# A change to a kernel

A Trainium2 kernel in Tile for eight cores. Each change is traced through the code before it is run; then its result is given, and at the end why.

## The inputs

From the reference program:

~~~python
D_MODEL = 1024
BATCH = 1
SEQ = 512
DEPTH = 1
PLE_DIM = 256
EPS = 1e-6
NEG_INF = -1e30
N_Q_HEADS = 8
N_KV_HEADS = 2
HEAD_DIM = 64
Q_PER_KV = N_Q_HEADS // N_KV_HEADS
WINDOW = 128
BLOCK = 128
LRU_WIDTH = D_MODEL
LRU_BLOCKS = 8
LRU_BLOCK_DIM = LRU_WIDTH // LRU_BLOCKS
CONV_WIDTH = 4
LRU_C = 8.0
PEER_HEADS = 8
PEER_KEYS = 128
PEER_N_EXPERTS = PEER_KEYS * PEER_KEYS
PEER_QDIM = 256
PEER_HALF = PEER_QDIM // 2
PEER_TOPK = 16
PEER_CHUNK = 128
Q_W = N_Q_HEADS * HEAD_DIM
KV_W = N_KV_HEADS * HEAD_DIM
SPLIT_POINTS = (Q_W, Q_W + KV_W, Q_W + 2 * KV_W, Q_W + 2 * KV_W + LRU_WIDTH,
                Q_W + 2 * KV_W + 2 * LRU_WIDTH, Q_W + 2 * KV_W + 2 * LRU_WIDTH + D_MODEL)
IN_WIDTH = Q_W + 2 * KV_W + 2 * LRU_WIDTH + 2 * D_MODEL
kernel_name = "hybrid_swa_rglru_peer_block"
_drawn_inputs = setup_float32
def setup_float32(seed: int = 0) -> dict:
    key = jax.random.key(0)
    ks = jax.random.split(key, 32)
    L, D = DEPTH, D_MODEL
    nrm = lambda k, shape, s: jax.random.normal(k, shape, jnp.float32) * s
    a0 = jax.random.uniform(ks[10], (L, LRU_WIDTH), jnp.float32, 0.9, 0.999)
    return {
        "x": nrm(ks[0], (BATCH, SEQ, D), 1.0),
        "p": nrm(ks[1], (L, BATCH, SEQ, PLE_DIM), 1.0),
        "norm_mix_g": 1.0 + nrm(ks[2], (L, D), 0.02),
        "w_in": nrm(ks[3], (L, D, IN_WIDTH), D ** -0.5),
        "attn_sink": nrm(ks[4], (L, N_Q_HEADS), 0.5),
        "conv_w": nrm(ks[5], (L, CONV_WIDTH, LRU_WIDTH), CONV_WIDTH ** -0.5),
        "conv_b": nrm(ks[6], (L, LRU_WIDTH), 0.02),
        "lru_wa": nrm(ks[7], (L, LRU_BLOCKS, LRU_BLOCK_DIM, LRU_BLOCK_DIM), LRU_BLOCK_DIM ** -0.5),
        "lru_ba": nrm(ks[8], (L, LRU_WIDTH), 0.02),
        "lru_wx": nrm(ks[9], (L, LRU_BLOCKS, LRU_BLOCK_DIM, LRU_BLOCK_DIM), LRU_BLOCK_DIM ** -0.5),
        "lru_bx": nrm(ks[11], (L, LRU_WIDTH), 0.02),
        "lru_lambda": jnp.log(a0) - jnp.log1p(-a0),
        "w_up_attn": nrm(ks[12], (L, Q_W, D), Q_W ** -0.5),
        "w_up_lru": nrm(ks[13], (L, LRU_WIDTH, D), LRU_WIDTH ** -0.5),
        "w_o": nrm(ks[14], (L, D, D), D ** -0.5),
        "norm_ffn_g": 1.0 + nrm(ks[15], (L, D), 0.02),
        "peer_wq": nrm(ks[16], (L, D, PEER_HEADS * PEER_QDIM), D ** -0.5),
        "peer_k1": nrm(ks[17], (L, PEER_KEYS, PEER_HALF), PEER_HALF ** -0.5),
        "peer_k2": nrm(ks[18], (L, PEER_KEYS, PEER_HALF), PEER_HALF ** -0.5),
        "peer_u": nrm(ks[19], (L, PEER_N_EXPERTS, D), D ** -0.5),
        "peer_v": nrm(ks[20], (L, PEER_N_EXPERTS, D), PEER_HEADS ** -0.5),
        "norm_ple_g": 1.0 + nrm(ks[21], (L, D), 0.02),
        "ple_w_gate": nrm(ks[22], (L, D, D), D ** -0.5),
        "ple_w_proj": nrm(ks[23], (L, PLE_DIM, D), PLE_DIM ** -0.5),
        "final_g": 1.0 + nrm(ks[24], (D,), 0.02),
    }
def setup_float32(seed=0):
    import zlib
    import numpy as np
    out = dict(_drawn_inputs(seed))
    spreads = {}
    factors = {'norm_mix_g': 3.489,
     'attn_sink': 29.846,
     'lru_ba': 8.0,
     'lru_bx': 8.0,
     'norm_ple_g': 64.0,
     'final_g': 8.143,
     'conv_b': 3.363,
     'norm_ffn_g': 8.0}
    for name, (base, spread) in spreads.items():
        noise = np.random.default_rng([zlib.crc32(name.encode()), seed]).standard_normal(out[name].shape)
        drawn = base * np.exp(spread * noise) if base else spread * noise
        out[name] = __import__('jax').numpy.asarray(drawn.astype(out[name].dtype))
    for name, factor in factors.items():
        out[name] = (out[name] * factor).astype(out[name].dtype)
    return out
def setup_inputs():
    return {k: jnp.asarray(v).astype(jnp.bfloat16) for k, v in setup_float32(0).items()}
~~~

## The kernel

This version passes the check below.

~~~python
import ml_dtypes
import numpy as np
import concourse.bass as bass
import concourse.tile as tile
from concourse import mybir
F32 = mybir.dt.float32
BF16 = mybir.dt.bfloat16
I32 = mybir.dt.int32
AF = mybir.ActivationFunctionType
OP = mybir.AluOpType
AX = mybir.AxisListType
ALL = ("core_a", "core_b", "hbm")
EPS = 1e-6
UNB = 11
ON_ACT = (0, 1, 3, 6, 8, 10, 11, 12, 13, 14, 15)
MS = ((range(0, 6), range(6, 8)), (range(0, 4), range(4, 7), range(7, 8)))
YI = ((0, 1), (2, 3, 4))
def input_shard_spec():
    return {
        "p": (None, None, ALL, None),
        "attn_sink": (None, ALL),
        "conv_w": (None, None, ALL),
        "conv_b": (None, ALL),
        "lru_wa": (None, ALL, None, None),
        "lru_ba": (None, ALL),
        "lru_wx": (None, ALL, None, None),
        "lru_bx": (None, ALL),
        "lru_lambda": (None, ALL),
        "peer_wq": (None, None, ALL),
        "peer_u": (None, ALL, None),
        "peer_v": (None, ALL, None),
    }
def kernel(tc: tile.TileContext, ins: dict, outs: list) -> None:
    nc = tc.nc
    out = outs[0]
    V, S, G, T, SY = nc.vector, nc.scalar, nc.gpsimd, nc.tensor, nc.sync
    x = ins["x"]
    NA = [16, 8, 5, 4, 3]
    codes = []
    for a in range(5):
        codes += [a * 16 + b for b in range(NA[a])]
    for a in range(5, 8):
        codes += [a * 16, a * 16 + 1]
    for a in range(8, 16):
        codes += [a * 16]
    NC = len(codes)
    tab = np.zeros((128, 128 + 16 + NC), np.float32)
    tab[:, 0:128] = np.arange(128)[None, :]
    tab[:, 128:144] = np.arange(16)[None, :]
    tab[:, 144:] = np.array(codes, np.float32)[None, :]
    tab_d = nc.inline_tensor(tab.astype(ml_dtypes.bfloat16), name="ctab")
    dist = (np.arange(128)[:, None] + 128 - np.arange(256)[None, :]).astype(np.float32)
    slopes = 2.0 ** (-np.arange(1, 9, dtype=np.float32))
    nb = np.where((dist >= 0) & (dist < 128), -dist * slopes[:, None, None], -1e30).reshape(8 * 128, 256)
    nb_d = nc.inline_tensor(nb.astype(ml_dtypes.bfloat16), name="nbt")
    from contextlib import ExitStack
    with ExitStack() as es:
        cp = es.enter_context(tc.sbuf_pool(name="const", bufs=1))
        rx = es.enter_context(tc.sbuf_pool(name="recv", bufs=1))
        wp = es.enter_context(tc.sbuf_pool(name="weights", bufs=1))
        ea = es.enter_context(ExitStack())
        wk = ea.enter_context(tc.sbuf_pool(name="workA", bufs=1))
        psA = es.enter_context(tc.psum_pool(name="psA", bufs=4))
        psT = es.enter_context(tc.psum_pool(name="psT", bufs=2))
        psB = es.enter_context(tc.psum_pool(name="psB", bufs=1))
        r_gate = rx.tile([128, 8, 128], BF16, name="r_gate")
        r_rec = rx.tile([128, 8, 64], BF16, name="r_rec")
        r_att = rx.tile([64, 8, 64], BF16, name="r_att")
        r_xn = [rx.tile([128, 8, 256], BF16, name=f"r_xn{i}") for i in range(2)]
        r_idx = rx.tile([128, 3, 64], BF16, name="r_idx")
        r_w = [rx.tile([128, 8, 512], BF16, name=f"r_w{i}") for i in range(2)]
        r_y = [rx.tile([128, 8, 32 * len(g)], BF16, name=f"r_y{i}") for i, g in enumerate(MS[0] + MS[1])]
        r_out = r_xn
        shared = [r_gate, r_rec, r_att, *r_xn, r_idx, *r_w, *r_y]
        es.enter_context(tc.manual_schedule(engines={mybir.EngineType.PE, mybir.EngineType.Activation,
                                                     mybir.EngineType.DVE, mybir.EngineType.SP}))
        xn_ = wk.tile([128, 4, 1024], BF16, name="xnat", tag="wo0")
        for i in range(4):
            SY.dma_start(out=xn_[:, i, :], in_=x[0, 128 * i:128 * i + 128, :])
        g1n = cp.tile([8, 128], BF16, name="g1n")
        S.dma_start(out=g1n[:], in_=ins["norm_mix_g"][0, :].rearrange("(k p) -> k p", p=128))
        lam = cp.tile([128, 1], BF16, name="lam")
        S.dma_start(out=lam[:], in_=ins["lru_lambda"][:].rearrange("o p -> p o"), allow_slow_non_contiguous=True)
        pid_s = nc.sync.partition_id()
        pid_g = nc.gpsimd.partition_id()
        wz = wk.tile([128, 512], BF16, name="wz", tag="lih")
        V.memset(wz[:], 0.0)
        ones_b = cp.tile([128, 128], BF16, name="ones_b")
        V.memset(ones_b[:], 1.0)
        idb = cp.tile([128, 128], BF16, name="idb")
        G.affine_select(out=idb[:], in_=ones_b[:], pattern=[[-1, 128]], compare_op=OP.is_equal, fill=0.0, base=0,
                        channel_multiplier=1)
        epst = cp.tile([128, 1], F32, name="epst")
        V.memset(epst[:], EPS)
        negt = cp.tile([128, 128], BF16, name="negt")
        V.memset(negt[:], -1e30)
        vecA = cp.tile([7, 128], BF16, name="vecA")
        G.dma_start(out=vecA[0:4, :], in_=ins["conv_w"][0])
        for i, nm in enumerate(["conv_b", "lru_ba", "lru_bx"]):
            G.dma_start(out=vecA[4 + i:5 + i, :], in_=ins[nm][0:1, :])
        nbias = cp.tile([128, 256], BF16, name="nbias")
        G.dma_start(out=nbias[:], in_=nb_d[bass.ds(pid_g * 128, 128), :])
        sink = cp.tile([128, 1], BF16, name="sink")
        G.dma_start(out=sink[:], in_=ins["attn_sink"][0:1, :].partition_broadcast(128))
        vecB = cp.tile([24, 128], BF16, name="vecB")
        for i, nm in enumerate(["norm_ffn_g", "norm_ple_g"]):
            G.dma_start(out=vecB[8 * i:8 * i + 8, :], in_=ins[nm][0, :].rearrange("(k p) -> k p", p=128))
        G.dma_start(out=vecB[16:24, :], in_=ins["final_g"][:].rearrange("(k p) -> k p", p=128))
        ctab = cp.tile([128, 144 + NC], BF16, name="ctab_s")
        G.dma_start(out=ctab[:], in_=tab_d[:, :])
        wsl = wk.tile([128, 8, 704], BF16, name="wsl")
        win = ins["w_in"][0].rearrange("(k p) n -> p k n", p=128)
        kvo = (pid_s // 4) * 64
        SY.dma_start(out=wsl[:, :, 0:128], in_=win[:, :, bass.ds(pid_s * 128 + 768, 128)])
        SY.dma_start(out=wsl[:, :, 128:192], in_=win[:, :, bass.ds(pid_s * 64, 64)])
        SY.dma_start(out=wsl[:, :, 192:256], in_=win[:, :, bass.ds(kvo + 512, 64)])
        wax = cp.tile([128, 2, 128], BF16, name="wax")
        SY.dma_start(out=wax[:, 0, :], in_=ins["lru_wa"][0, 0])
        SY.dma_start(out=wax[:, 1, :], in_=ins["lru_wx"][0, 0])
        SY.dma_start(out=wsl[:, :, 384:448], in_=win[:, :, bass.ds(kvo + 640, 64)])
        SY.dma_start(out=wsl[:, :, 256:384], in_=win[:, :, bass.ds(pid_s * 128 + 1792, 128)])
        SY.dma_start(out=wsl[:, :, 448:576], in_=win[:, :, bass.ds(pid_s * 128 + 2816, 128)])
        SY.dma_start(out=wsl[:, :, 576:704], in_=win[:, :, bass.ds(pid_s * 128 + 3840, 128)])
        xown = cp.tile([64, 1024], BF16, name="xown")
        SY.dma_start(out=xown[:], in_=x[0, bass.ds(pid_s * 64, 64), :])
        kk_n = cp.tile([128, 2, 128], BF16, name="kk_n")
        SY.dma_start(out=kk_n[:, 0, :], in_=ins["peer_k1"][0])
        SY.dma_start(out=kk_n[:, 1, :], in_=ins["peer_k2"][0])
        pown = cp.tile([64, 256], BF16, name="pown")
        SY.dma_start(out=pown[:], in_=ins["p"][0, 0])
        un = []
        unp = ea.enter_context(tc.sbuf_pool(name="unp", bufs=UNB - 3))
        wq = wp.tile([128, 8, 256], BF16, name="wq")
        for e in range(16):
            if e < UNB:
                t = unp.tile([128, 1024], BF16, name="un")
            else:
                t = wp.tile([128, 1024], BF16, name=f"unl{e}")
            un.append(t)
        def load_un(e):
            SY.dma_start(out=un[e][:], in_=ins["peer_u"][0, 128 * e:128 * e + 128, :])
        for e in range(2):
            load_un(e)
        wupl = wk.tile([128, 8, 1024], BF16, name="wupl")
        SY.dma_start(out=wupl[:], in_=ins["w_up_lru"][0].rearrange("(k p) n -> p k n", p=128))
        wupa = wk.tile([128, 4, 1024], BF16, name="wupa")
        SY.dma_start(out=wupa[:], in_=ins["w_up_attn"][0].rearrange("(k p) n -> p k n", p=128))
        cc = es.enter_context(tc.collective(replica_groups=[list(range(8))],
                                            shared_outs=[t[:] for t in shared], sems=18))
        sm = cc.sems
        A2A = "R p S f -> S p R f"
        wrm = psB.tile([128, 512], F32, name="wrm", tag="b0")
        for i in range(10):
            T.matmul(wrm[:], ones_b[:], wz[:], start=True, stop=True)
        S.preload_act_table(AF.Sqrt)
        g1p = psT.tile([128, 8], BF16, name="g1p", tag="tp")
        T.transpose(g1p[:], g1n[:], idb[0:8, 0:8])
        for i in range(4):
            T.matmul(wrm[:], ones_b[:], wz[:], start=True, stop=True)
        ssum = wk.tile([128, 4], F32, name="ssum")
        sqa = wk.tile([128, 1024], BF16, name="sqa", tag="av")
        sqv = wk.tile([128, 1024], BF16, name="sqv", tag="tt")
        def sq_act(i, sl, j):
            S.activation(sqa[:, sl], xn_[:, i, sl], AF.Square, accum_out=ssum[:, j:j + 1])
        full = slice(0, 1024)
        def sq_dve(i, sl, j):
            V.scalar_tensor_tensor(sqv[:, sl], xn_[:, i, sl], 1.0, xn_[:, i, sl], OP.mult, OP.mult,
                                   accum_out=ssum[:, j:j + 1])
        sq_act(0, full, 0)
        sq_dve(1, full, 1)
        g1 = cp.tile([128, 8], F32, name="g1")
        V.tensor_copy(g1[:], g1p[:])
        sq_act(2, full, 2)
        sq_dve(3, full, 3)
        xhi = wk.tile([128, 8, 512], BF16, name="xhi", tag="xhi")
        xlo = wk.tile([128, 8, 512], BF16, name="xlo", tag="wo1")
        def flip(k):
            pool, tg_ = (psA, "mm") if k % 2 else (psT, "tp")
            tp = pool.tile([128, 512], BF16, name="xtp", tag=tg_)
            for i in range(4):
                T.transpose(tp[:, 128 * i:128 * i + 128], xn_[:, i, 128 * k:128 * k + 128], idb[:])
            S.activation(xhi[:, k, :], tp[:], AF.Copy, scale=g1[:, k:k + 1])
            V.scalar_tensor_tensor(xlo[:, k, :], tp[:], g1[:, k:k + 1], xhi[:, k, :], OP.mult, OP.subtract)
        def pmm(ps, c0, m, part, k, first, last):
            T.matmul(ps[:], wsl[:, k, c0:c0 + m], part[:, k, :], start=first, stop=last)
        rstd = wk.tile([128, 4], F32, name="rstd")
        rsh = wk.tile([128, 4], BF16, name="rsh")
        rsl = wk.tile([128, 4], F32, name="rsl")
        dgh = wk.tile([128, 4, 128], BF16, name="dgh")
        dgl = wk.tile([128, 4, 128], BF16, name="dgl")
        ps_lx = psA.tile([128, 512], F32, name="ps_lx", tag="mm")
        ps_qk = psA.tile([128, 512], F32, name="ps_qk", tag="mm")
        flip(0)
        flip(1)
        flip(2)
        S.activation(rstd[:], ssum[:], AF.Sqrt, scale=1.0 / 1024, bias=epst[:])
        V.reciprocal(rstd[:], rstd[:])
        V.tensor_copy(rsh[:], rstd[:])
        V.tensor_tensor(rsl[:], rstd[:], rsh[:], OP.subtract)
        for i in range(4):
            G.tensor_scalar(dgh[:, i, :], idb[:], rstd[:, i:i + 1], None, OP.mult)
            G.tensor_scalar(dgl[:, i, :], idb[:], rsl[:, i:i + 1], None, OP.mult)
        hb = cp.tile([128, 2], F32, name="hb")
        for k in range(8):
            pmm(ps_lx, 0, 128, xhi, k, k == 0, False)
            if k == 7:
                prb = psA.tile([128, 512], F32, name="prb", tag="mm")
                for i in range(4):
                    T.matmul(prb[:, 128 * i:128 * i + 128], ones_b[:], dgh[:, i, :], start=True, stop=False)
                    T.matmul(prb[:, 128 * i:128 * i + 128], ones_b[:], dgl[:, i, :], start=False, stop=True)
                rbc = wk.tile([128, 512], F32, name="rbc")
                S.copy(rbc[:], prb[:])
            if k >= 1:
                pmm(ps_lx, 0, 128, xlo, k - 1, False, False)
            if k + 3 < 8:
                flip(k + 3)
            if k == 5:
                vpA = psA.tile([128, 7], BF16, name="vpA", tag="mm")
                T.transpose(vpA[:], vecA[:], idb[0:7, 0:7])
                vA = cp.tile([128, 7], F32, name="vA")
                V.tensor_copy(vA[:], vpA[:])
        pmm(ps_lx, 0, 128, xlo, 7, False, True)
        wo = [wk.tile([128, 4, 1024], BF16, name=f"wo{hf}", tag=f"wo{hf}") for hf in range(2)]
        for hf in range(2):
            SY.dma_start(out=wo[hf][:], in_=ins["w_o"][0, 512 * hf:512 * hf + 512, :].rearrange("(k p) n -> p k n", p=128))
        HV = [slice(0, 256), slice(256, 512)]
        li = wk.tile([128, 512], F32, name="li", tag="li")
        lih = wk.tile([128, 512], BF16, name="lih", tag="lih")
        lil = wk.tile([128, 512], BF16, name="lil")
        lx = wk.tile([128, 512], F32, name="lx", tag="ex")
        for h in range(2):
            V.tensor_tensor(lx[:, HV[h]], ps_lx[:, HV[h]], rbc[:, HV[h]], OP.mult)
            S.activation(li[:, HV[h]], lx[:, HV[h]], AF.Identity, scale=vA[:, 3:4], bias=vA[:, 4:5])
        hc = cp.tile([128, 1], F32, name="hc")
        nhc = cp.tile([128, 1], F32, name="nhc")
        S.activation(hc[:], lam[:], AF.Softplus, scale=-1.0)
        S.preload_act_table(AF.Exp)
        def conv(h):
            for tap in (2, 1, 0):
                d = 3 - tap
                a, b = (d if h == 0 else 256), HV[h].stop
                V.scalar_tensor_tensor(li[:, a:b], lx[:, a - d:b - d], vA[:, tap:tap + 1], li[:, a:b], OP.mult, OP.add)
        def conv_b(h):
            V.tensor_copy(lih[:, HV[h]], li[:, HV[h]])
            V.tensor_tensor(lil[:, HV[h]], li[:, HV[h]], lih[:, HV[h]], OP.subtract)
        ps_r = psA.tile([128, 512], F32, name="ps_r", tag="mm")
        ps_i = psA.tile([128, 512], F32, name="ps_i", tag="mm")
        def rgates(h):
            for j, ps in enumerate((ps_r, ps_i)):
                T.matmul(ps[:, HV[h]], wax[:, j, :], lih[:, HV[h]], start=True, stop=False)
                T.matmul(ps[:, HV[h]], wax[:, j, :], lil[:, HV[h]], start=False, stop=True)
        rt = wk.tile([128, 512], F32, name="rt")
        it = wk.tile([128, 512], F32, name="it")
        av = wk.tile([128, 512], F32, name="av")
        tt = wk.tile([128, 512], F32, name="tt")
        a2 = wk.tile([128, 512], F32, name="a2")
        hs = wk.tile([128, 512], F32, name="hs", tag="rt")
        rec = wk.tile([128, 512], BF16, name="rec")
        def lru_act(h):
            S.activation(rt[:, HV[h]], ps_r[:, HV[h]], AF.Tanh, scale=0.5, bias=hb[:, 0:1])
            S.activation(it[:, HV[h]], ps_i[:, HV[h]], AF.Tanh, scale=0.5, bias=hb[:, 1:2])
            S.activation(av[:, HV[h]], rt[:, HV[h]], AF.Exp, scale=nhc[:], bias=nhc[:])
            S.activation(tt[:, HV[h]], rt[:, HV[h]], AF.Tanh, scale=hc[:], bias=hc[:])
            G.tensor_tensor(a2[:, HV[h]], av[:, HV[h]], av[:, HV[h]], OP.mult)
        def lru_mid(h):
            V.scalar_tensor_tensor(it[:, HV[h]], it[:, HV[h]], 1.0, li[:, HV[h]], OP.add, OP.mult)
            V.scalar_tensor_tensor(tt[:, HV[h]], a2[:, HV[h]], 1.0, tt[:, HV[h]], OP.add, OP.mult)
        for k in range(8):
            pmm(ps_qk, 128, 128, xhi, k, k == 0, False)
        for k in range(6):
            pmm(ps_qk, 128, 128, xlo, k, False, False)
        V.tensor_scalar(hb[:], vA[:, 5:7], 0.5, None, OP.mult)
        conv(0)
        conv_b(0)
        V.tensor_scalar(hc[:], hc[:], 4.0, None, OP.mult)
        V.tensor_scalar(nhc[:], hc[:], -1.0, None, OP.mult)
        rgates(0)
        for k in range(6, 8):
            pmm(ps_qk, 128, 128, xlo, k, False, k == 7)
        conv(1)
        lru_act(0)
        sc = [psB.tile([128, 2, 256], F32, name=f"sc{i}", tag=f"b{i}") for i in range(2)]
        T.matmul(sc[0][:, 0, 0:128], idb[:], negt[:], start=True, stop=False)
        T.matmul(sc[0][:, 0, 128:256], idb[:], nbias[:, 128:256], start=False, stop=False)
        for b in range(1, 4):
            T.matmul(sc[b // 2][:, b % 2, :], idb[:], nbias[:], start=(b == 2), stop=False)
        vps2 = psT.tile([128, 4, 64], F32, name="vps2", tag="tp")
        for i in range(4):
            for k in range(8):
                T.matmul(vps2[:, i, :], xhi[:, k, 128 * i:128 * i + 128], wsl[:, k, 384:448],
                         start=(k == 0), stop=(k == 7))
        qT = wk.tile([64, 512], F32, name="qT", tag="qT")
        kT = wk.tile([64, 512], F32, name="kT", tag="kT")
        V.scalar_tensor_tensor(qT[:], ps_qk[0:64, :], 0.125, rbc[0:64, :], OP.mult, OP.mult)
        V.tensor_tensor(kT[:], ps_qk[64:128, :], rbc[64:128, :], OP.mult)
        conv_b(1)
        for b in range(4):
            if b == 2:
                rgates(1)
                lru_act(1)
            q0, k0 = 128 * b, max(128 * b - 128, 0)
            T.matmul(sc[b // 2][:, b % 2, 128 * (b == 0):256], qT[:, q0:q0 + 128], kT[:, k0:q0 + 128],
                     start=False, stop=(b % 2 == 1))
        sinkf = cp.tile([128, 1], F32, name="sinkf")
        V.tensor_copy(sinkf[:], sink[:])
        lru_mid(0)
        mx = wk.tile([128, 4], F32, name="mx")
        ex = wk.tile([128, 4, 256], BF16, name="ex")
        zs = wk.tile([128, 4], F32, name="zs")
        es_ = wk.tile([128, 4], F32, name="es_")
        for p in range(2):
            ps2 = slice(2 * p, 2 * p + 2)
            V.tensor_reduce(mx[:, ps2], sc[p][:], AX.X, OP.max)
            V.tensor_scalar(mx[:, ps2], mx[:, ps2], sinkf[:], -1.0, OP.max, OP.mult)
            S.activation(es_[:, ps2], mx[:, ps2], AF.Exp, bias=sinkf[:])
            for b in (2 * p, 2 * p + 1):
                S.activation(ex[:, b, :], sc[p][:, b % 2, :], AF.Exp, bias=mx[:, b:b + 1], accum_out=zs[:, b:b + 1])
        lru_mid(1)
        ps_lg = psA.tile([128, 512], F32, name="ps_lg", tag="mm")
        for k in range(8):
            pmm(ps_lg, 256, 128, xhi, k, k == 0, k == 7)
        vN = wk.tile([128, 4, 64], BF16, name="vN")
        V.tensor_tensor(vN[:], vps2[:], rstd[:].unsqueeze(2).to_broadcast([128, 4, 64]), OP.mult)
        for h in range(2):
            S.activation(tt[:, HV[h]], tt[:, HV[h]], AF.Sqrt)
        lgs = wk.tile([128, 512], F32, name="lgs", tag="qT")
        V.tensor_tensor(lgs[:], ps_lg[:], rbc[:], OP.mult)
        V.tensor_tensor(zs[:], zs[:], es_[:], OP.add)
        V.reciprocal(zs[:], zs[:])
        dgz = wk.tile([128, 4, 128], BF16, name="dgz")
        for b in range(4):
            V.tensor_scalar(dgz[:, b, :], idb[:], zs[:, b:b + 1], None, OP.mult)
        gsb = wk.tile([128, 8, 128], BF16, name="gsb")
        ps_g = [psA.tile([128, 512], F32, name=f"ps_g{i}", tag="mm") for i in range(2)]
        def mgate(i, ks):
            for k in ks:
                pmm(ps_g[i], 448 + 128 * i, 128, xhi, k, k == 0, k == 7)
        mgate(0, range(8))
        ptp = [psB.tile([128, 4, 128], F32, name=f"ptp{i}", tag=f"b{i}") for i in range(2)]
        for b in range(4):
            for j in range(2):
                if b or j:
                    T.matmul(ptp[b // 2][:, 2 * (b % 2) + j, :], ex[:, b, 128 * j:128 * j + 128], dgz[:, b, :],
                             start=True, stop=True)
        pT = wk.tile([128, 8, 128], BF16, name="pT")
        gt = [wk.tile([128, 512], F32, name=f"gt{i}", tag=("li", "qT")[i]) for i in range(2)]
        V.tensor_tensor(gt[0][:], ps_g[0][:], rbc[:], OP.mult)
        V.tensor_copy(pT[:, 1:4, :], ptp[0][:, 1:4, :])
        S.copy(pT[:, 4:8, :], ptp[1][:])
        lgg = wk.tile([128, 512], F32, name="lgg", tag="kT")
        S.activation(lgg[:], lgs[:], AF.Gelu_apprx_tanh)
        for h in range(2):
            V.scalar_tensor_tensor(tt[:, HV[h]], it[:, HV[h]], 0.5, tt[:, HV[h]], OP.mult, OP.mult)
            if h == 1:
                break
            V.tensor_tensor_scan(hs[:, HV[h]], av[:, HV[h]], tt[:, HV[h]], 0.0,
                                 OP.mult, OP.add)
        mgate(1, range(4))
        ao = psA.tile([64, 512], F32, name="ao", tag="mm")
        for b in range(4):
            if b:
                T.matmul(ao[:, 128 * b:128 * b + 128], vN[:, b - 1, :], pT[:, 2 * b, :], start=True, stop=False)
            T.matmul(ao[:, 128 * b:128 * b + 128], vN[:, b, :], pT[:, 2 * b + 1, :], start=(b == 0), stop=True)
        att = wk.tile([64, 512], BF16, name="att")
        V.tensor_copy(att[:], ao[:])
        V.tensor_tensor_scan(hs[:, HV[1]], av[:, HV[1]], tt[:, HV[1]], hs[:, 255:256], OP.mult, OP.add)
        n = cc.remote_dma_broadcast_einops(r_att[:], att[:].rearrange("p (s t) -> p s t", s=8),
                                           remote_sem=sm[2], rearrange=A2A)
        cc.wait_inc(sm[2], n, acquire=[r_att[:]])
        V.tensor_tensor(rec[:], hs[:], lgg[:], OP.mult)
        n = cc.remote_dma_broadcast_einops(r_rec[:], rec[:].rearrange("p (s t) -> p s t", s=8),
                                           remote_sem=sm[1], rearrange=A2A)
        cc.wait_inc(sm[1], n, acquire=[r_rec[:]])
        for e in range(2, 4):
            load_un(e)
        gate_d = cp.tile([1, 2, 64], BF16, name="gate_d")
        SY.dma_start(out=gate_d[:, 0], in_=rec[0:1, 0:64])
        for e in range(4, UNB):
            load_un(e)
        SY.dma_start(out=wq[:], in_=ins["peer_wq"][0].rearrange("(k p) n -> p k n", p=128))
        mgate(1, range(4, 8))
        V.tensor_tensor(gt[1][:], ps_g[1][:], rbc[:], OP.mult)
        for i in range(2):
            S.activation(gsb[:, :, 64 * i:64 * i + 64], gt[i][:].rearrange("p (s t) -> p s t", s=8), AF.Tanh, scale=0.5)
        n = cc.remote_dma_broadcast_einops(r_gate[:], gsb[:], remote_sem=sm[0], rearrange=A2A)
        cc.wait_inc(sm[0], n, acquire=[r_gate[:]])
        S.preload_act_table_set("natural_log_exp_and_others")
        uT = wp.tile([128, 8, 2048], BF16, name="uT", tag="uT")
        ups = {}
        def flip_mm(e, k0=0, k1=8):
            pool, tg_ = (psT, "tp") if e % 2 else (psA, "mm")
            if k0 == 0:
                ups[e] = pool.tile([128, 8, 128], BF16, name="up", tag=tg_)
            for k in range(k0, k1):
                T.transpose(ups[e][:, k, :], un[e][:, 128 * k:128 * k + 128], idb[:])
        def flip_ev(e):
            (S.copy if e in ON_ACT else V.tensor_copy)(uT[:, :, 128 * e:128 * e + 128], ups[e][:])
        io16x = cp.tile([128, 16, 64], BF16, name="io16x")
        G.tensor_copy(io16x[:], ctab[:, 128:144].unsqueeze(2).to_broadcast([128, 16, 64]))
        iota_i = cp.tile([128, 128], I32, name="iota_i")
        G.tensor_copy(iota_i[:], ctab[:, 0:128])
        code_i = cp.tile([128, NC], I32, name="code_i")
        G.tensor_copy(code_i[:], ctab[:, 144:])
        iota3 = cp.tile([128, 128, 8], BF16, name="iota3")
        G.tensor_copy(iota3[:], ctab[:, 0:128].unsqueeze(2).to_broadcast([128, 128, 8]))
        sml = psT.tile([128, 920], BF16, name="sml", tag="tp")
        for k in range(8):
            T.transpose(sml[:, 64 * k:64 * k + 64], xown[:, 128 * k:128 * k + 128], idb[0:64, 0:64])
        for h in range(2):
            T.transpose(sml[:, 512 + 128 * h:640 + 128 * h], kk_n[:, h, :], idb[:])
            T.transpose(sml[:, 768 + 64 * h:832 + 64 * h], pown[:, 128 * h:128 * h + 128], idb[0:64, 0:64])
        T.transpose(sml[:, 896:920], vecB[:], idb[0:24, 0:24])
        flip_mm(0)
        flip_ev(0)
        flip_mm(1)
        flip_ev(1)
        at2 = wk.tile([128, 4, 64], BF16, name="at2")
        ra = r_att[:].rearrange("p (a b) t -> p a b t", b=2)
        V.tensor_copy(at2[0:64], ra[:, :, 0, :])
        V.tensor_copy(at2[64:128], ra[:, :, 1, :])
        xoT = cp.tile([128, 8, 64], F32, name="xoT")
        V.tensor_copy(xoT[:], sml[:, 0:512].rearrange("p (k t) -> p k t", k=8))
        vB = cp.tile([128, 24], F32, name="vB")
        V.tensor_copy(vB[:], sml[:, 896:920])
        g2, g3, g4 = (vB[:, 8 * i:8 * i + 8] for i in range(3))
        kT_ = cp.tile([128, 2, 128], BF16, name="kT_")
        V.tensor_copy(kT_[:], sml[:, 512:768].rearrange("p (h k) -> p h k", h=2))
        plT = cp.tile([128, 2, 64], BF16, name="plT")
        V.tensor_copy(plT[:], sml[:, 768:896].rearrange("p (h t) -> p h t", h=2))
        pUa = psA.tile([128, 8, 64], F32, name="pUa", tag="mm")
        for j in range(8):
            for h in range(4):
                T.matmul(pUa[:, j, :], wupa[:, h, 128 * j:128 * j + 128], at2[:, h, :], start=(h == 0), stop=(h == 3))
        pUl = [psA.tile([128, 4, 64], F32, name=f"pUl{i}", tag="mm") for i in range(2)]
        for j in range(8):
            for h in range(8):
                T.matmul(pUl[j // 4][:, j % 4, :], wupl[:, h, 128 * j:128 * j + 128], r_rec[:, h, :],
                         start=(h == 0), stop=(h == 7))
        ml = wk.tile([128, 8, 64], F32, name="ml", tag="li")
        ma = wk.tile([128, 8, 64], F32, name="ma", tag="it")
        mT = wk.tile([128, 8, 64], BF16, name="mT", tag="lil")
        V.scalar_tensor_tensor(ma[:], r_gate[:, :, 0:64], 1.0, pUa[:], OP.add, OP.mult)
        JH = [slice(0, 4), slice(4, 8)]
        for h in range(2):
            V.scalar_tensor_tensor(ml[:, JH[h]], r_gate[:, JH[h], 64:128], 1.0, pUl[h][:], OP.add, OP.mult)
            V.tensor_tensor(mT[:, JH[h]], ml[:, JH[h]], ma[:, JH[h]], OP.add)
        flip_mm(2)
        ph = [psA.tile([128, 4, 64], F32, name=f"ph{i}", tag="mm") for i in range(2)]
        for h, dh in ((0, 0), (0, 1), (1, 0), (1, 1)):
            for d in range(4):
                for j in range(4):
                    dd = 4 * dh + d
                    T.matmul(ph[dh][:, d, :], wo[h][:, j, 128 * dd:128 * dd + 128], mT[:, 4 * h + j, :],
                             start=(h == 0 and d == 0 and j == 0), stop=(h == 1 and d == 3 and j == 3))
        flip_mm(3, 0, 6)
        h1 = cp.tile([128, 8, 64], F32, name="h1")
        sq = wk.tile([128, 8, 64], BF16, name="sq", tag="lih")
        hg2 = wk.tile([128, 8, 64], F32, name="hg2", tag="av")
        pn = psA.tile([128, 64], F32, name="pn", tag="mm")
        for h in range(2):
            V.scalar_tensor_tensor(h1[:, JH[h]], ph[h][:], 0.5, xoT[:, JH[h]], OP.mult, OP.add)
            S.activation(sq[:, JH[h]], h1[:, JH[h]], AF.Square)
        V.tensor_tensor(hg2[:], h1[:], g2.unsqueeze(2).to_broadcast([128, 8, 64]), OP.mult)
        flip_ev(2)
        for k in range(8):
            if k == 4:
                flip_mm(3, 6, 8)
            T.matmul(pn[:], ones_b[:], sq[:, k, :], start=(k == 0), stop=(k == 7))
        ms = wk.tile([128, 64], F32, name="ms")
        S.activation(ms[:], pn[:], AF.Ln, scale=1.0 / 1024, bias=epst[:])
        S.activation(ms[:], ms[:], AF.Exp, scale=-0.5)
        xn2 = cp.tile([128, 8, 64], BF16, name="xn2")
        for h in range(2):
            V.tensor_tensor(xn2[:, JH[h]], hg2[:, JH[h]], ms[:].unsqueeze(1).to_broadcast([128, 4, 64]), OP.mult)
            sem = sm[3 + 10 * h]
            n = cc.remote_dma_broadcast_einops(r_xn[h][:], xn2[:, JH[h]].rearrange("p k t -> p (k t)"),
                                               remote_sem=sem, repeat="R p f -> S p R f")
            cc.wait_inc(sem, n, acquire=[r_xn[h][:]])
        flip_ev(3)
        for e in range(4, UNB):
            flip_mm(e)
            flip_ev(e)
        SY.dma_start(out=gate_d[:, 1], in_=xn2[0:1, 7, :])
        for e in range(UNB, 16):
            load_un(e)
        ea.close()
        wk = es.enter_context(tc.sbuf_pool(name="workB", bufs=1, reuse_waits="tile"))
        vw = wk.tile([128, 16, 1024], BF16, name="vw")
        for q in range(4):
            SY.dma_start(out=vw[:, 4 * q:4 * q + 4, :],
                         in_=ins["peer_v"][0, 512 * q:512 * q + 512, :].rearrange("(k p) n -> p k n", p=128))
        wpp = wk.tile([128, 2, 1024], BF16, name="wpp")
        SY.dma_start(out=wpp[:], in_=ins["ple_w_proj"][0].rearrange("(k p) n -> p k n", p=128))
        xv = [r_xn[i][:].rearrange("p r (k t) -> p k r t", k=4) for i in range(2)]
        xa = lambda k: xv[k // 4][:, k % 4]
        act = wk.tile([128, 16, 512], BF16, name="act")
        def up(lo, hi=None):
            for e in range(lo, (lo if hi is None else hi) + 1):
                pu = psA.tile([128, 512], F32, name="pu", tag="mm")
                for k in range(8):
                    T.matmul(pu[:], uT[:, k, 128 * e:128 * e + 128], xa(k), start=(k == 0), stop=(k == 7))
                S.activation(act[:, e, :], pu[:], AF.Gelu_apprx_tanh)
        qh = wk.tile([128, 2, 512], BF16, name="qh", tag="qh")
        ql = wk.tile([128, 2, 512], BF16, name="ql", tag="ql")
        for h in range(2):
            pq = psA.tile([128, 512], F32, name="pq", tag="mm")
            for k in range(8):
                T.matmul(pq[:], wq[:, k, 128 * h:128 * h + 128], xa(k), start=(k == 0), stop=(k == 7))
            S.copy(qh[:, h, :], pq[:])
            V.tensor_tensor(ql[:, h, :], pq[:], qh[:, h, :], OP.subtract)
        up(0)
        psc = [psB.tile([128, 2, 2, 128], F32, name=f"psc{i}", tag=f"b{i}") for i in range(2)]
        for i in range(4):
            for h in range(2):
                T.matmul(psc[i // 2][:, i % 2, h, :], qh[:, h, 128 * i:128 * i + 128], kT_[:, h, :], start=True, stop=False)
                T.matmul(psc[i // 2][:, i % 2, h, :], ql[:, h, 128 * i:128 * i + 128], kT_[:, h, :], start=False, stop=True)
        scp = wk.tile([128, 4, 2, 128], F32, name="scp", tag="wst0")
        for i in range(2):
            V.scalar_tensor_tensor(scp[:, 2 * i:2 * i + 2].rearrange("p t h k -> p (t h) k").bitcast(I32),
                                   psc[i][:].rearrange("p t h k -> p (t h) k").bitcast(I32), -128,
                                   iota_i[:].unsqueeze(1).to_broadcast([128, 4, 128]),
                                   OP.bitwise_and, OP.bitwise_or)
        top = wk.tile([128, 4, 2, 16], F32, name="top")
        scr = wk.tile([128, 4, 2, 128], F32, name="scr", tag="wst1")
        for i in range(4):
            for h in range(2):
                V.max(top[:, i, h, 0:8], scp[:, i, h, :])
                V.match_replace(scr[:, i, h, :], top[:, i, h, 0:8], scp[:, i, h, :], -3e38)
                V.max(top[:, i, h, 8:16], scr[:, i, h, :])
        ti = wk.tile([128, 4, 2, 16], I32, name="ti")
        V.tensor_scalar(ti[:], top[:].bitcast(I32), 127, None, OP.bitwise_and)
        tib = wk.tile([128, 4, 2, 16], BF16, name="tib")
        V.tensor_copy(tib[:], ti[:])
        tibx = wk.tile([128, 2, 16, 4, 16], BF16, name="tibx", tag="wst0")
        cand = wk.tile([128, 4, NC], F32, name="cand")
        off = 0
        for a in range(5):
            m = NA[a]
            V.tensor_tensor(cand[:, :, off:off + m], top[:, :, 0, a:a + 1].to_broadcast([128, 4, m]),
                            top[:, :, 1, 0:m], OP.add)
            off += m
        V.tensor_tensor(cand[:, :, off:off + 6].rearrange("p t (a b) -> p t a b", a=3),
                        top[:, :, 0, 5:8].unsqueeze(3).to_broadcast([128, 4, 3, 2]),
                        top[:, :, 1, 0:2].unsqueeze(2).to_broadcast([128, 4, 3, 2]), OP.add)
        off += 6
        V.tensor_tensor(cand[:, :, off:off + 8], top[:, :, 0, 8:16],
                        top[:, :, 1, 0:1].to_broadcast([128, 4, 8]), OP.add)
        V.scalar_tensor_tensor(cand[:].bitcast(I32), cand[:].bitcast(I32), -256,
                               code_i[:].unsqueeze(1).to_broadcast([128, 4, NC]), OP.bitwise_and, OP.bitwise_or)
        sel = wk.tile([128, 4, 16], F32, name="sel")
        cr = wk.tile([128, 4, NC], F32, name="cr")
        for i in range(4):
            V.max(sel[:, i, 0:8], cand[:, i, :])
            V.match_replace(cr[:, i, :], sel[:, i, 0:8], cand[:, i, :], -3e38)
            V.max(sel[:, i, 8:16], cr[:, i, :])
        trip = wk.tile([128, 4, 3, 16], BF16, name="trip")
        sd = wk.tile([128, 4, 16], F32, name="sd")
        V.tensor_tensor(sd[:], sel[:], sel[:, :, 0:1].to_broadcast([128, 4, 16]), OP.subtract)
        for h in range(2):
            G.tensor_copy(tibx[:, h].rearrange("p a t k -> p t a k"),
                   tib[:, :, h, :].unsqueeze(3).to_broadcast([128, 4, 16, 16]))
        for e in range(UNB, 16):
            if e - UNB < 4:
                up(e - UNB + 1)
            flip_mm(e)
            flip_ev(e)
            if e == 14:
                S.activation(sd[:], sd[:], AF.Exp)
        up(5)
        sz = wk.tile([128, 4], F32, name="sz")
        ci = wk.tile([128, 2, 64], I32, name="ci")
        cb = wk.tile([128, 2, 64], BF16, name="cb")
        sel_i = sel[:].rearrange("p t k -> p (t k)").bitcast(I32)
        V.tensor_scalar(ci[:, 0], sel_i, 4, 15, OP.logical_shift_right, OP.bitwise_and)
        V.tensor_scalar(ci[:, 1], sel_i, 15, None, OP.bitwise_and)
        V.tensor_copy(cb[:], ci[:])
        eq = wk.tile([128, 2, 16, 64], BF16, name="eq", tag="wst1")
        V.tensor_tensor(eq[:], cb[:].unsqueeze(2).to_broadcast([128, 2, 16, 64]),
                        io16x[:].unsqueeze(1).to_broadcast([128, 2, 16, 64]), OP.is_equal)
        V.tensor_tensor(eq[:], eq[:], tibx[:].rearrange("p h a t k -> p h a (t k)"), OP.mult)
        for w in (8, 4, 2):
            V.tensor_tensor(eq[:, :, 0:w], eq[:, :, 0:w], eq[:, :, w:2 * w], OP.add)
            if w == 8:
                V.tensor_reduce(sz[:], sd[:], AX.X, OP.add)
            if w == 4:
                V.reciprocal(sz[:], sz[:])
            if w == 2:
                V.tensor_tensor(trip[:, :, 2, :], sd[:], sz[:].unsqueeze(2).to_broadcast([128, 4, 16]), OP.mult)
        V.tensor_tensor(trip[:, :, 0:2, :].rearrange("p t h k -> p h t k"),
                        eq[:, :, 0].rearrange("p h (t k) -> p h t k", t=4),
                        eq[:, :, 1].rearrange("p h (t k) -> p h t k", t=4), OP.add)
        up(6, 7)
        tpt = psT.tile([16, 2, 512], BF16, name="tpt", tag="tp")
        tpt2 = psT.tile([16, 512], BF16, name="tpt2", tag="tp")
        for i in range(4):
            for q in range(3):
                dst = tpt[:, q, 128 * i:128 * i + 128] if q < 2 else tpt2[:, 128 * i:128 * i + 128]
                T.transpose(dst, trip[:, i, q, :], idb[:])
        tsb = wk.tile([16, 3, 512], BF16, name="tsb")
        V.tensor_copy(tsb[:, 0:2, :], tpt[:])
        S.copy(tsb[:, 2, :], tpt2[:])
        n = cc.remote_dma_broadcast_einops(r_idx[:], tsb[:].rearrange("p q (s t) -> p q s t", s=8),
                                           remote_sem=sm[4], rearrange="R p q S t -> S (R p) q t")
        cc.wait_inc(sm[4], n, acquire=[r_idx[:]])
        up(8)
        ppj = psT.tile([128, 8, 64], F32, name="ppj", tag="tp")
        for j in range(8):
            for k in range(2):
                T.matmul(ppj[:, j, :], wpp[:, k, 128 * j:128 * j + 128], plT[:, k, :], start=(k == 0), stop=(k == 1))
        pps = wk.tile([128, 8, 64], F32, name="pps", tag="qh")
        S.activation(pps[:], ppj[:], AF.Copy, scale=0.5)
        ohp = es.enter_context(tc.sbuf_pool(name="ohp", bufs=2))
        idxb = wk.tile([128, 3, 64], BF16, name="idxb")
        V.tensor_copy(idxb[:], r_idx[:])
        h2 = wk.tile([128, 8, 64], F32, name="h2")
        wst = [wk.tile([128, 8, 16, 32], BF16, name=f"wst{hf}", tag=f"wst{hf}") for hf in range(2)]
        def build(c):
            hf, c_ = c // 4, c % 4
            t0 = 8 * c
            oa = ohp.tile([128, 128, 8], BF16, name="oa")
            ob = ohp.tile([128, 128, 8], BF16, name="ob")
            bc = lambda q: idxb[:, q, t0:t0 + 8].unsqueeze(1).to_broadcast([128, 128, 8])
            V.tensor_tensor(ob[:], iota3[:], bc(1), OP.is_equal)
            V.tensor_tensor(oa[:], iota3[:], bc(0), OP.is_equal)
            V.tensor_tensor(oa[:], oa[:], bc(2), OP.mult)
            for t4 in range(2):
                pw = psT.tile([128, 4, 8, 16], F32, name="pw", tag="tp")
                for q in range(4):
                    T.matmul(pw[:, q].rearrange("p s i -> p (s i)"), ob[:, :, 4 * t4 + q], oa[:, :, 4 * t4 + q],
                             start=True, stop=True)
                lo = 8 * c_ + 4 * t4
                S.copy(wst[hf][:, :, :, lo:lo + 4].rearrange("p s i t -> p t s i"), pw[:])
            if c_ == 3:
                n = cc.remote_dma_broadcast_einops(r_w[hf][:], wst[hf][:].rearrange("p s i t -> p s (i t)"),
                                                   remote_sem=sm[5 + hf], rearrange=A2A)
                cc.wait_inc(sm[5 + hf], n, acquire=[r_w[hf][:]])
        wpg = wp.tile([128, 8, 1024], BF16, name="wpg", tag="uT")
        def weigh(hf):
            for e0, ne in ((0, 2), (2, 2), (4, 4), (8, 4), (12, 4)):
                av_ = act[:, e0:e0 + ne, :].rearrange("p e (r h t) -> p e r h t", r=8, h=2)[:, :, :, hf, :]
                wv_ = r_w[hf][:].rearrange("p r (i t) -> p i r t", i=16)[:, e0:e0 + ne]
                V.tensor_tensor(av_, av_, wv_, OP.mult)
        ys = {}
        def down(hf, *ms_, mid=None):
            for m in ms_:
                c = [m in g for g in MS[hf]].index(True)
                mm, nm = m - MS[hf][c].start, len(MS[hf][c])
                i = YI[hf][c]
                sem = sm[(7, 8, 9, 10, 13 + 3)[i]]
                if mm == 0:
                    ys[i] = wk.tile([128, 8, nm, 32], BF16, name=f"ys{i}")
                py = psA.tile([128, 256], F32, name="py", tag="mm")
                for e in range(16):
                    T.matmul(py[:].rearrange("p (r t) -> p r t", r=8), vw[:, e, 128 * m:128 * m + 128],
                             act[:, e, :].rearrange("p (r h t) -> p r h t", r=8, h=2)[:, :, hf, :],
                             start=(e == 0), stop=(e == 15))
                    if e == 9 and mid is not None:
                        mid()
                S.copy(ys[i][:, :, mm, :], py[:].rearrange("p (s t) -> p s t", s=8))
                if mm == nm - 1:
                    n = cc.remote_dma_broadcast_einops(r_y[i][:], ys[i][:].rearrange("p s m t -> p s (m t)"),
                                                       remote_sem=sem, rearrange=A2A)
                    cc.wait_inc(sem, n, acquire=[r_y[i][:]])
        pg, pn3 = {}, {}
        hg = wk.tile([128, 2, 8, 32], BF16, name="hg3")
        sq3 = wk.tile([128, 2, 8, 32], BF16, name="sq3")
        ov = out[0].rearrange("(r h t) (q d) -> h q t r d", r=8, h=2, q=4)
        def fold(hf, c):
            i = YI[hf][c]
            g = MS[hf][c]
            nm = len(g)
            pf = psT.tile([128, 32 * nm], F32, name="pf", tag="tp")
            for r in range(8):
                T.matmul(pf[:], idb[:], r_y[i][:, r, :], start=(r == 0), stop=(r == 7))
            ms_ = slice(g.start, g.stop)
            sl = (slice(None), ms_, slice(32 * hf, 32 * hf + 32))
            V.tensor_tensor(h2[sl], h1[sl], pf[:].rearrange("p (m t) -> p m t", m=nm), OP.add)
            V.tensor_tensor(hg[:, hf, ms_, :], h2[sl], g3[:, ms_].unsqueeze(2).to_broadcast([128, nm, 32]), OP.mult)
            S.activation(sq3[:, hf, ms_, :], h2[sl], AF.Square)
        def fold_b(hf, c):
            if c == 0:
                pg[hf] = psB.tile([128, 8, 32], F32, name="pg", tag=f"b{hf}")
            if c == len(MS[hf]) - 1:
                pn3[hf] = psT.tile([128, 32], F32, name="pn3", tag="tp")
                for k in range(8):
                    T.matmul(pn3[hf][:], ones_b[:], sq3[:, hf, k, :], start=(k == 0), stop=(k == 7))
            for j in range(8):
                for k in MS[hf][c]:
                    T.matmul(pg[hf][:, j, :], wpg[:, k, 128 * j:128 * j + 128], hg[:, hf, k, :],
                             start=(k == 0 and j == 0), stop=(k == 7 and j == 7))
        st = {}
        def post_a(hf):
            hs_ = slice(32 * hf, 32 * hf + 32)
            pn = pn3[hf]
            rs = wk.tile([128, 32], F32, name="rs3", tag="rs3", bufs=2)
            S.activation(rs[:], pn[:], AF.Abs_reciprocal_sqrt, scale=1.0 / 1024, bias=epst[:])
            tg = wk.tile([128, 8, 32], F32, name="tg", tag="tg", bufs=2)
            V.tensor_tensor(tg[:], pg[hf][:], rs[:].unsqueeze(1).to_broadcast([128, 8, 32]), OP.mult)
            S.activation(tg[:], tg[:], AF.Tanh, scale=0.5)
            V.scalar_tensor_tensor(tg[:], tg[:], 1.0, pps[:, :, hs_], OP.add, OP.mult)
            S.preload_act_table(AF.Abs_reciprocal_sqrt)
            h3 = wk.tile([128, 8, 32], F32, name="h3", tag="h3", bufs=2)
            V.tensor_tensor(h3[:], h2[:, :, hs_], tg[:], OP.add)
            sq4 = wk.tile([128, 8, 32], BF16, name="sq4", tag="sq4", bufs=2)
            V.tensor_tensor(sq4[:], h3[:], h3[:], OP.mult)
            hg4 = wk.tile([128, 8, 32], BF16, name="hg4", tag="hg4", bufs=2)
            V.tensor_tensor(hg4[:], h3[:], g4.unsqueeze(2).to_broadcast([128, 8, 32]), OP.mult)
            st[hf] = sq4, hg4
        def post_b(hf):
            sq4, hg4 = st[hf]
            pn4 = psT.tile([128, 1], F32, name="pn4", tag="tp")
            po = psT.tile([128, 2, 128], BF16, name="po", tag="tp")
            for q in range(4):
                for k in range(8):
                    T.matmul(pn4[32 * q:32 * q + 32, :], sq4[:, k, :], ones_b[:, 0:1], start=(k == 0), stop=(k == 7))
            for k in range(8):
                q = k // 2
                T.transpose(po[32 * q:32 * q + 32, k % 2, :], hg4[:, k, :], idb[:])
            rs4 = wk.tile([128, 1], F32, name="rs4", tag="rs4", bufs=2)
            S.activation(rs4[:], pn4[:], AF.Abs_reciprocal_sqrt, scale=1.0 / 1024, bias=epst[:])
            osb = wk.tile([128, 256], BF16, name="osb", tag="osb", bufs=2)
            V.tensor_scalar(osb[:], po[:].rearrange("p k t -> p (k t)"), rs4[:], None, OP.mult)
            nz = 4 if hf else 1
            for z in range(nz):
                pz = slice(128 // nz * z, 128 // nz * (z + 1))
                sem = sm[(11, 12, 14, 15, 17)[hf + z]]
                n = cc.remote_dma_broadcast_einops(r_out[hf][pz], osb[pz], remote_sem=sem, repeat="R p f -> S p R f")
                cc.wait_inc(sem, n, acquire=[r_out[hf][pz]])
                for q in range(4 // nz * z, 4 // nz * (z + 1)):
                    (SY if q % 2 or not hf else S).dma_start(out=ov[hf, q], in_=r_out[hf][32 * q:32 * q + 32])
        up(9, 10)
        build(0)
        up(11)
        build(1)
        up(12)
        build(2)
        up(13)
        build(3)
        up(14)
        build(4)
        up(15)
        build(5)
        weigh(0)
        down(0, 0, 1)
        build(6)
        down(0, 2)
        build(7)
        weigh(1)
        for q in range(4):
            SY.dma_start(out=wpg[:, 2 * q:2 * q + 2, :],
                         in_=ins["ple_w_gate"][0, 256 * q:256 * q + 256, :].rearrange("(k p) n -> p k n", p=128))
        S.preload_act_table(AF.Abs_reciprocal_sqrt)
        down(0, 3, 4, 5, 6, 7)
        fold(0, 0)
        down(1, 0)
        fold_b(0, 0)
        down(1, 1)
        fold(0, 1)
        down(1, 2)
        fold_b(0, 1)
        post_a(0)
        down(1, 3)
        down(1, 4, mid=lambda: post_b(0))
        down(1, 5, 6)
        down(1, 7, mid=lambda: fold(1, 0))
        S.preload_act_table(AF.Abs_reciprocal_sqrt)
        fold_b(1, 0)
        fold(1, 1)
        fold_b(1, 1)
        fold(1, 2)
        fold_b(1, 2)
        post_a(1)
        post_b(1)
~~~

## The check

Each version is built for the chip and then run in the instruction-level simulator with its race detector on. The run must end, and the outputs must be finite and agree with the reference within bounds. A version can fail by a data race, a semaphore race, a deadlock, NaN or inf, wrong values, a read of memory that it has not written, or a refusal by the build. The simulator fills memory that was never written with NaN and refuses most reads of bytes that still belong to an earlier tile. Tile gives a tile its slot at its first write; tiles of one tag take their slots in the order in which the code first writes them, while other ready work may be reordered; a deadlock over slots is found when the kernel is built.

## Change 1, to the kernel above

~~~diff
--- before.py
+++ after.py
@@ -693,12 +693,12 @@
             hs_ = slice(32 * hf, 32 * hf + 32)
             pn = pn3[hf]
             rs = wk.tile([128, 32], F32, name="rs3", tag="rs3", bufs=2)
-            S.activation(rs[:], pn[:], AF.Abs_reciprocal_sqrt, scale=1.0 / 1024, bias=epst[:])
+            V.tensor_scalar(rs[:], pn[:], 1.0 / 1024, EPS, OP.mult, OP.add)
+            G.tensor_scalar(rs[:], rs[:], -0.5, None, OP.pow)
             tg = wk.tile([128, 8, 32], F32, name="tg", tag="tg", bufs=2)
             V.tensor_tensor(tg[:], pg[hf][:], rs[:].unsqueeze(1).to_broadcast([128, 8, 32]), OP.mult)
             S.activation(tg[:], tg[:], AF.Tanh, scale=0.5)
             V.scalar_tensor_tensor(tg[:], tg[:], 1.0, pps[:, :, hs_], OP.add, OP.mult)
-            S.preload_act_table(AF.Abs_reciprocal_sqrt)
             h3 = wk.tile([128, 8, 32], F32, name="h3", tag="h3", bufs=2)
             V.tensor_tensor(h3[:], h2[:, :, hs_], tg[:], OP.add)
             sq4 = wk.tile([128, 8, 32], BF16, name="sq4", tag="sq4", bufs=2)
@@ -717,7 +717,8 @@
                 q = k // 2
                 T.transpose(po[32 * q:32 * q + 32, k % 2, :], hg4[:, k, :], idb[:])
             rs4 = wk.tile([128, 1], F32, name="rs4", tag="rs4", bufs=2)
-            S.activation(rs4[:], pn4[:], AF.Abs_reciprocal_sqrt, scale=1.0 / 1024, bias=epst[:])
+            V.tensor_scalar(rs4[:], pn4[:], 1.0 / 1024, EPS, OP.mult, OP.add)
+            G.tensor_scalar(rs4[:], rs4[:], -0.5, None, OP.pow)
             osb = wk.tile([128, 256], BF16, name="osb", tag="osb", bufs=2)
             V.tensor_scalar(osb[:], po[:].rearrange("p k t -> p (k t)"), rs4[:], None, OP.mult)
             nz = 4 if hf else 1
@@ -749,7 +750,6 @@
         for q in range(4):
             SY.dma_start(out=wpg[:, 2 * q:2 * q + 2, :],
                          in_=ins["ple_w_gate"][0, 256 * q:256 * q + 256, :].rearrange("(k p) n -> p k n", p=128))
-        S.preload_act_table(AF.Abs_reciprocal_sqrt)
         down(0, 3, 4, 5, 6, 7)
         fold(0, 0)
         down(1, 0)
@@ -763,7 +763,6 @@
         down(1, 4, mid=lambda: post_b(0))
         down(1, 5, 6)
         down(1, 7, mid=lambda: fold(1, 0))
-        S.preload_act_table(AF.Abs_reciprocal_sqrt)
         fold_b(1, 0)
         fold(1, 1)
         fold_b(1, 1)
~~~

### Trace

1. Hunks.
   - Hunk 1, `post_a`: the ACT `Abs_reciprocal_sqrt` from `pn` (PSUM, psT tag `tp`) into `rs` (SBUF F32 [128,32], tag `rs3`, bufs 2) becomes a DVE `mult, add` and an in-place GpSimd `pow`. One preload goes.
   - Hunk 2, `post_b`: the same for `pn4` [128,1] into `rs4`, tag `rs4`, bufs 2.
   - Hunk 3: the preload before `down(0, 3, ...)` goes.
   - Hunk 4: the preload before `fold_b(1, 0)` goes.
   - No shape, tag, collective semaphore or pool size changes.

2. Is the arithmetic the same? Before: 1/sqrt(|pn/1024 + epst|), with `V.memset(epst[:], EPS)` and EPS = 1e-6. After: (pn·(1/1024) + 1e-6)^(-0.5). `pn3` and `pn4` sum squares (`sq3` by Square, `sq4` by h3·h3) against `ones_b`, so each base is at least 1e-6 and positive. No NaN comes from a negative base and no inf from zero. The largest possible result is 1000, finite. Closed on values.

3. Operands of the new DVE lines: `V.tensor_scalar(rs[:], pn[:], ...)` has one PSUM input, F32, and an SBUF output. The PSUM page allows one PSUM tensor input on VectorE, and immediates are fp32. `pn4[:]` is [128,1] F32 over all 128 partitions; its four groups at `32 * q:32 * q + 32` write all of them. Legal.

4. Does GpSimd touch PSUM? `G.tensor_scalar(rs[:], rs[:], -0.5, None, OP.pow)` names only `rs`, from `wk`, an SBUF pool; `rs4` likewise. The Trainium skill's "GpSimd cannot touch PSUM" rule is kept. On whether `pow` is accepted there, the Trainium skill does not say. The form, one op with a None second scalar on F32 SBUF, matches `G.tensor_scalar(dgh[:, i, :], idb[:], rstd[:, i:i + 1], None, OP.mult)` apart from the operation and the immediate. The operation remains a small open risk, with no printed line against it.

5. Ordering. DVE writes `rs`, GpSimd reads and rewrites it, DVE reads it in `V.tensor_tensor(tg[:], pg[hf][:], rs[:]...)`. All are accesses to one Tile tile, so RAW and WAW edges carry semaphores. In-place is element by element at identical addresses: each core owns its 16 partitions of both input and output, so the cross-core Pool hazard does not arise. For `rs4`, the reader is the pointer scalar of `osb`, again cross-engine with an edge from the pow.

6. Can the DVE queue block in a cycle? DVE is in the manual set, in written order: scale of `pn`, then `tg`. `tg` waits for Pool, and Pool waits only for the scale, which stands earlier. Pool is absent from `manual_schedule(engines={PE, Activation, DVE, SP})`, so Tile orders it by dependencies. In `post_a(0)` the pow needs `pn3[0]`, which needs `sq3` from `fold(0, 1)`, which needs `r_y[1]`. Its send comes from `down(0, 7)`, before `down(1, 0)`. Later sends such as `down(1, 3)` do not feed this pow. Even if remote sends use the Pool queue, every core's pow waits only on earlier sends, so no cross-core cycle follows. In `post_b(1)` the four sends need `osb`, which needs `rs4`: pow first is forced.

7. PSUM slots. psT has two slots. In `fold_b(0, 1)` `pn3` takes one and is released by the DVE read. `post_b(0)` runs in `down(1, 4)` after e == 9: `pn4` and `po` take both slots. PE writes both without waiting for rs4; then DVE reads `pn4`, Pool raises, DVE reads `po`. The next `tp` tile is `pf` in `fold(1, 0)`, during `down(1, 7)`, and waits for the read of `pn4`, whose slot is released first. Nothing in the reads needs that tile. For hf = 1, `pf` of `fold(1, 2)` is read before `pn3`'s reader in DVE order, and `pn4` and `po` follow. No slot deadlock. Bank accesses move from ACT to DVE, and bank edges follow the new engine.

8. Space: `rs3` and `rs4` keep size and count, and no tile is added. Closed.

9. Preloads. Could removing them leave a wrong ACT table? The ScalarE page says a back-end pass puts a load before each activation that needs one. The code also runs `AF.Gelu_apprx_tanh` in `up` after only `preload_act_table_set("natural_log_exp_and_others")`, with an Exp between, so explicit preloads are hints. Remaining functions in the tail are Tanh, Square and Copy; no `Abs_reciprocal_sqrt` use is left. Preloads produce no tile and no semaphore that another line waits for. Closed.

10. Other readers: `epst` is still written and read by the earlier Sqrt and Ln. `hs_` and `pn = pn3[hf]` remain defined. `EPS` is a module constant. `rs` is written in full, [128,32] from [128,32], before the pow reads it.

11. Weighing: no fault follows from the printed lines. The riskiest new access is the GpSimd in-place `pow` between two DVE instructions. It is closed by `rs` and `rs4` being SBUF tiles with tracked edges, and by the scale standing ahead of the consumer on DVE. The residue is acceptance of `pow` on GpSimd. The forecast is a pass.

Verdict before the run: it passes the check (chance of passing: 86 in 100).

### Result

The version was refused by the build.

~~~text
AssertionError: tensor_scalar on nc.gpsimd: op0=pow and op1=bypass must each be one of bypass, add, subtract, mult, max, min, is_equal, is_gt, is_ge, is_le, is_lt, the Pool engine's TENSOR_SCALAR op set (neuron-cc: NCC_IXCG966 "Instruction engine check failed (Pool)"; a bit-vector op pair is a Vector-engine-only form there, NCC_IBIR766). not_equal and the bit-vector ops run on nc.vector.tensor_scalar; divide, pow, mod and abs_max on neither engine's tensor_scalar
~~~

## Trying a fix

The build refuses the pair op0=pow, op1=bypass of a GpSimd tensor_scalar: pow is outside the Pool engine's set and, by the same message, on neither engine's tensor_scalar. Change 1 wrote that pair twice, in `G.tensor_scalar(rs[:], rs[:], -0.5, None, OP.pow)` of `post_a` and in its twin on `rs4` in `post_b`. The `dgh` line is accepted because its operation is mult, so the matching form proved nothing; moving pow to V would be refused too. A repair that keeps the rest of the change has to raise the prepared base to -0.5 and here does so without `Abs_reciprocal_sqrt`. The kernel already does so for `ms`: Ln, then Exp with scale=-0.5. Both pow lines become that in-place pair; the DVE scaling lines stay, and the preloads stay removed. Only the root returns to ACT, since that line is the fault.

~~~diff
--- before.py
+++ after.py
@@ -695,5 +695,6 @@
             rs = wk.tile([128, 32], F32, name="rs3", tag="rs3", bufs=2)
             V.tensor_scalar(rs[:], pn[:], 1.0 / 1024, EPS, OP.mult, OP.add)
-            G.tensor_scalar(rs[:], rs[:], -0.5, None, OP.pow)
+            S.activation(rs[:], rs[:], AF.Ln)
+            S.activation(rs[:], rs[:], AF.Exp, scale=-0.5)
             tg = wk.tile([128, 8, 32], F32, name="tg", tag="tg", bufs=2)
             V.tensor_tensor(tg[:], pg[hf][:], rs[:].unsqueeze(1).to_broadcast([128, 8, 32]), OP.mult)
@@ -719,5 +720,6 @@
             rs4 = wk.tile([128, 1], F32, name="rs4", tag="rs4", bufs=2)
             V.tensor_scalar(rs4[:], pn4[:], 1.0 / 1024, EPS, OP.mult, OP.add)
-            G.tensor_scalar(rs4[:], rs4[:], -0.5, None, OP.pow)
+            S.activation(rs4[:], rs4[:], AF.Ln)
+            S.activation(rs4[:], rs4[:], AF.Exp, scale=-0.5)
             osb = wk.tile([128, 256], BF16, name="osb", tag="osb", bufs=2)
             V.tensor_scalar(osb[:], po[:].rearrange("p k t -> p (k t)"), rs4[:], None, OP.mult)
~~~

No pow is left. Each base is at least 1e-6, so Ln is finite and Exp gives at most about 1000. ACT now waits for a DVE line written before it, and the DVE reader of `rs` or `rs4` stands after it, so no cycle forms. No tile or byte is added. Without preloads, Ln and Exp rely on the automatic table load, as the Gelu of `up` does after a preload of another set. The remaining risk is small. Chance of passing: 93 in 100.

The patched version passed the check.

The run confirms that Ln and Exp build in place of both pow lines and that the values stay within bounds without the three preloads; the patched version was not run on a chip. The patch cures the fault for the check. It gives up part of the change: the root returns to ACT, so Pool no longer takes it over. No run tested the `rs` and `rs4` edits apart.

## Why change 1 failed

The deciding rule is the builder's: which ALU operations are accepted depends on the engine and on the instruction together, and an assertion enforces it in the build. It comes from the message alone. Before the change these lines were protected because ACT took the reciprocal root in one `Abs_reciprocal_sqrt` with scale and bias, so no ALU power was asked of any engine.

On a chip. The build refuses this version, so no program exists and nothing reaches a chip.

The trace in hindsight. Step 4 went wrong. It named the right question, whether `pow` is accepted on GpSimd, then leaned on the `dgh` line, which differs "apart from the operation and the immediate". The operation was the very thing in doubt. The step also overstated the match: `idb` and `dgh` are BF16, not F32, and that line does not write in place. Step 11 carried the point as a residue and still forecast a pass at 86.

Both `G.tensor_scalar` lines printed before the change use `OP.mult`, and `OP.pow` stands nowhere in that kernel, so the code held no evidence of acceptance. The list of operations appears only in the build's message, after the forecast; knowing it would have decided the case.

Step 7 is right for hf = 1 that `pf` of `fold(1, 2)` is read before `pn3`'s reader; it leaves unsaid that `fold_b(1, 2)` allocates `pn3` after that `pf`. No cycle follows from it. Steps 3 and 9 hold: the patched version keeps the DVE scaling lines and the removal of the preloads, and it passes.

To carry over. When a change introduces an ALU operation not used before on that engine, check the exact triple of engine, instruction and operation: `tensor_scalar` refuses `pow` on Pool and on the Vector engine alike. A neighbouring line with another operation proves nothing; a form that the kernel already builds, such as Ln followed by Exp with scale=-0.5, does.
